# A change to a kernel

A Trainium2 kernel in Tile. Each change is traced through the code before it is run; then its result is given, and at the end why.

## The inputs

From the reference program:

~~~python
D_MODEL = 1024
BATCH = 1
SEQ = 512
DEPTH = 1
N_Q_HEADS = 16
N_KV_HEADS = 2
HEAD_DIM = 64
Q_PER_KV = N_Q_HEADS // N_KV_HEADS
WINDOW = 128
BLOCK = 128
ROPE_THETA = 500000.0
ROPE_DIM = HEAD_DIM // 4
ATTN_W = N_Q_HEADS * HEAD_DIM
KV_W = N_KV_HEADS * HEAD_DIM
CONV_CH = D_MODEL
CONV_WIDTH = 31
D_FF = 2816
PLE_DIM = 256
EPS = 1e-6
NEG_INF = -1e30
SPLIT_SIZES = (ATTN_W, KV_W, KV_W, 2 * CONV_CH, 2 * D_MODEL)
D_IN = sum(SPLIT_SIZES)
CHUNK = 64
MIX_WIDTH = D_MODEL
POOL_WIDTH = MIX_WIDTH // 2
POOL_WINDOWS = (2, 4, 8, 16)
POOL_GROUPS = len(POOL_WINDOWS)
POOL_GROUP_DIM = POOL_WIDTH // POOL_GROUPS
DN_WIDTH = MIX_WIDTH - POOL_WIDTH
DN_HEADS = 4
DN_HEAD_DIM = DN_WIDTH // DN_HEADS
CONV_K = 4
IN_COLS = POOL_WIDTH + 4 * DN_WIDTH + 2 * DN_HEADS
MEM_LEN = 256
XA_HEADS = 4
XA_HEAD_DIM = D_MODEL // XA_HEADS
D_FF_2 = 4 * D_MODEL
_drawn_inputs = setup_inputs
def setup_inputs(seed=0):
    out = dict(first_inputs(seed))
    for name, value in second_inputs(seed + 1).items():
        if name != "x":
            out[name + "_2"] = value
    return out
def setup_inputs(seed=0):
    import zlib
    import numpy as np
    out = dict(_drawn_inputs(seed))
    spreads = {}
    factors = {'q_norm': 8.0,
     'k_norm': 8.0,
     'sinks': 8.0,
     'dw_b': 4.417,
     'conv_ln_g': 2.899,
     'conv_ln_b': 8.0,
     'ffn2_norm': 2.922,
     'ple_gate_norm': 5.893,
     'a_log_2': 3.201,
     'dt_bias_2': 8.0,
     'dn_out_norm_g_2': 4.824,
     'norm_xattn_g_2': 8.0,
     'mem_norm_g_2': 8.0,
     'norm_mlp_g_2': 7.014}
    for name, (base, spread) in spreads.items():
        noise = np.random.default_rng([zlib.crc32(name.encode()), seed]).standard_normal(out[name].shape)
        drawn = base * np.exp(spread * noise) if base else spread * noise
        out[name] = __import__('jax').numpy.asarray(drawn.astype(out[name].dtype))
    for name, factor in factors.items():
        out[name] = (out[name] * factor).astype(out[name].dtype)
    return out
~~~

## The kernel

This version passes the check below. Parts that the changes do not touch are left out, as marked.

~~~python
import math
from contextlib import ExitStack
import numpy as np
import concourse.bass as bass
import concourse.tile as tile
from concourse import mybir
F32 = mybir.dt.float32
F32R = mybir.dt.float32r
AF = mybir.ActivationFunctionType
ALU = mybir.AluOpType
AX = mybir.AxisListType
P = 128
S = 512
D = 1024
ND = D // P
EPS = 1e-6
NEG = -1e30
VEC_COLS = [
    ("ffn1_norm", 8), ("mix_norm", 8), ("ffn2_norm", 8), ("ple_norm", 8), ("ple_gate_norm", 8),
    ("q_norm", 1), ("q_norm_r", 1), ("k_norm", 1), ("sinks", 16), ("dw_w", 31 * 8), ("dw_b", 8),
    ("conv_ln_g", 8), ("conv_ln_b", 8),
    ("norm_mix_g_2", 8), ("pool_scale_2", 4), ("conv_w_2", 48), ("a_log_2", 16), ("dt_bias_2", 16),
# ... lines 23 to 29 left out
NVEC = _o
CST_COLS = [
# ... lines 32 to 38 left out
NCST = _o
MIX_ORDER = [0, 1]
# ... lines 41 to 43 left out
XA_ORDER = [("w_xk_2", m) for m in range(3)]
for _h in range(4):
    for _m in (2 * _h, 2 * _h + 1):
        XA_ORDER.append(("w_xq_2", _m))
        if 3 + _m < 8:
            XA_ORDER.append(("w_xk_2", 3 + _m))
    XA_ORDER += [("w_xv_2", 2 * _h), ("w_xv_2", 2 * _h + 1)]
def unit_plan():
    plan = []
    def add(name, ids, nb=8):
        for i in ids:
            plan.append((name, i, nb))
    def ffn(tag):
        for lo, hi in ((0, 8), (8, 16), (16, 22)):
            for j in range(lo, hi):
                add(tag + "_wgu", [j, 22 + j])
            add(tag + "_wdown" + str(lo // 8), range(8), hi - lo)
    ffn("ffn1")
    add("w_in", [8, 9])
    for c in range(8):
# ... lines 64 to 68 left out
    add("w_out", range(8))
    ffn("ffn2")
    add("ple_proj", range(8), 2)
    add("ple_gate_w", range(8))
# ... lines 73 to 86 left out
class Kern:
    def __init__(self, ctx, tc, a, out, plan):
        self.tc, self.nc, self.a, self.out = tc, tc.nc, a, out
        nc = self.nc
        pool = lambda n, **k: ctx.enter_context(tc.tile_pool(name=n, **k))
        self.pc = pool("cst", bufs=1)
        self.pb = pool("big", bufs=1)
        self.pt = pool("tmp", bufs=1)
        self.pw = pool("wts", bufs=1)
        self.dr = pool("dram", bufs=1, space=bass.MemoryType.DRAM)
        self.ps = pool("psum", bufs=1, space=bass.MemoryType.PSUM)
        self.n = 0
        self.plan, self.pos = plan, 0
        self.staged, self.split_ = {}, {}
        self.bg = []
    def nm(self, s):
        self.n += 1
        return f"{s}_{self.n}"
    def big(self, s, dt=F32):
        return self.pb.tile([P, 8, S], dt, tag="b16", name=self.nm(s), bufs=5)
    def c5(self, s, bufs=10):
        return self.pm.tile([P, 542], F32, tag="c5", name=self.nm(s), bufs=bufs)
    def t2(self, s, dt=F32, cols=S, tag="t2", bufs=6):
        pool = self.pm if tag == "qs" else self.pt
        return pool.tile([P, cols], dt, tag=tag, name=self.nm(s), bufs=bufs)
    def mm(self):
        return self.ps.tile([P, S], F32, tag="mm", name=self.nm("mm"), bufs=self.MM)
    def pbig(self):
        return self.pq.tile([P, 2 * S], F32, tag="pbig", name=self.nm("pbig"), bufs=2)
    def pd(self):
        return self.pq.tile([P, S], F32, tag="pd", name=self.nm("pd"), bufs=4)
    def phase(self, name):
        ctx = ExitStack()
        self.pm = ctx.enter_context(self.tc.tile_pool(name=name, bufs=1))
        self.pq = ctx.enter_context(self.tc.tile_pool(name=name + "_ps", bufs=1, space=bass.MemoryType.PSUM))
        return ctx
    def sm(self):
        return self.ps.tile([P, S], F32, tag="sm", name=self.nm("sm"), bufs=4 - self.MM)
    def vcol(self, name, i=0, n=1):
        o = VOFF[name] + i
        return self.vec[:, o:o + n]
    def ccol(self, name, lo=0, n=None):
        o = COFF[name] + lo
        n = n if n is not None else dict(CST_COLS)[name]
        return self.cst[:, o:o + n]
    AHEAD_DMA, AHEAD_SPLIT, BOOST, MM = 4, 2, 400, 3
    def w_dma(self, i, parts=1):
        if i >= len(self.plan) or i in self.staged:
            return
        name, idx, nb = self.plan[i]
        st = self.pw.tile([P, nb * P], F32, tag="wst", name=self.nm("wst"), bufs=2)
        self.staged[i] = st
        n = nb * P // parts
        for p in range(parts):
            self.nc.sync.dma_start(st[:, p * n:p * n + n], self.a[name][idx][:, p * n:p * n + n])
    def w_split(self, i, parts=1):
        if i >= len(self.plan) or i in self.split_:
            return
        self.w_dma(i)
        nb = self.plan[i][2]
        st = self.staged[i]
        h = self.pw.tile([P, nb * P], F32R, tag="wh", name=self.nm("wh"), bufs=3)
        l = self.pw.tile([P, nb * P], F32R, tag="wl", name=self.nm("wl"), bufs=3)
        self.split_[i] = (h, l)
        n = nb * P // parts
        for p in range(parts):
            c = slice(p * n, p * n + n)
            self.nc.scalar.copy(h[:, c], st[:, c])
            self.nc.vector.tensor_tensor(out=l[:, c], in0=st[:, c], in1=h[:, c].bitcast(F32), op=ALU.subtract)
    def w_prefetch(self, n=None):
        for i in range(self.pos, self.pos + (n or self.AHEAD_SPLIT)):
            self.w_split(i)
        for i in range(self.pos, self.pos + self.AHEAD_DMA):
            self.w_dma(i)
    def w_get(self, name, idx):
        assert self.plan[self.pos][:2] == (name, idx), (self.plan[self.pos], name, idx)
        i = self.pos
        self.w_split(i)
        self.pos += 1
        self.staged.pop(i)
        return self.split_.pop(i)
    def tick(self):
        live = []
        for g in self.bg:
            try:
                next(g)
                live.append(g)
            except StopIteration:
                pass
        self.bg = live
    def drain(self):
        while self.bg:
            self.tick()
    def mark(self, label):
        pass
    def mm3(self, ps, h, l, xh, xl, first, last):
        mm = self.nc.tensor.matmul
        self.last_mm = mm(ps, h, xh, start=first, stop=False)
        mm(ps, h, xl, start=False, stop=False)
        mm(ps, l, xh, start=False, stop=last)
    def unit(self, name, idx, xs, evac, N=S, fill=0, mid=None):
        self.mark(f"{name}/{idx}")
        wh, wl = self.w_get(name, idx)
        ps = self.mm()
        nb = len(xs)
        for k, (xh, xl) in enumerate(xs):
            sl = slice(k * P, k * P + P)
            self.mm3(ps[:, :N], wh[:, sl], wl[:, sl], xh, xl, k == 0, k == nb - 1)
            if k == 0 and fill:
                self.take(fill, self.last_mm)
            if k == nb // 2 and mid:
                mid()
        with self.tc.high_priority(offset=self.BOOST):
            self.w_prefetch()
            evac(ps)
        self.tick()
    def group(self, entries, xs, part, drain=False, fill=0):
        begun = []
        for i, (name, m, evac) in enumerate(entries):
            self.mark(f"{name}/{m}")
            wh, wl = self.w_get(name, m)
            ps = self.mm()
            begun.append((wh, wl, ps, evac))
            for k in range(part):
                sl = slice(k * P, k * P + P)
                self.mm3(ps[:], wh[:, sl], wl[:, sl], *xs[k], k == 0, False)
                if k == 0 and fill:
                    self.take(fill, self.last_mm)
            with self.tc.high_priority(offset=self.BOOST):
                self.w_prefetch(max(1, min(self.AHEAD_SPLIT, 2 - i)))
            if drain:
                self.tick()
        if drain:
            self.drain()
        for wh, wl, ps, evac in begun:
            for k in range(part, len(xs)):
                sl = slice(k * P, k * P + P)
                self.mm3(ps[:], wh[:, sl], wl[:, sl], *xs[k], False, k == len(xs) - 1)
            with self.tc.high_priority(offset=self.BOOST):
                self.w_prefetch()
                evac(ps)
            if not drain:
                self.tick()
    def units(self, name, n, xs, first, part, evac, fill=0):
        if first:
            self.group([(name, m, lambda ps, m=m: evac(m, ps)) for m in range(first)], xs, part, True, fill)
        for m in range(first, n):
            self.unit(name, m, xs, lambda ps: evac(m, ps), fill=fill)
    def boost(self, n):
        return self.tc.high_priority(offset=n)
    def split(self, h, l, src, col=None):
        nc = self.nc
        if col is None:
            nc.scalar.copy(h, src)
            nc.vector.tensor_tensor(out=l, in0=src, in1=h.bitcast(F32), op=ALU.subtract)
        else:
            nc.scalar.activation(h, src, AF.Copy, scale=col)
            nc.vector.scalar_tensor_tensor(out=l, in0=src, scalar=col, in1=h.bitcast(F32),
                                           op0=ALU.mult, op1=ALU.subtract)
    def rsqrt(self, ps, n, out, N=S, after=None):
        nc = self.nc
        lnv, r0, v = self.t2("lnv")[:, :N], self.t2("r0")[:, :N], self.t2("rv")[:, :N]
        ln = nc.scalar.activation(lnv, ps, AF.Ln, scale=1.0 / n, bias=self.ccol("eps"))
        if after is not None:
            self.preload("natural_log_exp_and_others", after, ln)
        nc.vector.tensor_scalar(out=v, in0=ps, scalar1=1.0 / n, scalar2=EPS, op0=ALU.mult, op1=ALU.add)
        nc.scalar.activation(r0, lnv, AF.Exp, scale=-0.5)
        nc.scalar.square(lnv, r0)
        nc.vector.scalar_tensor_tensor(out=v, in0=v, scalar=-0.5, in1=lnv, op0=ALU.mult, op1=ALU.mult)
        nc.vector.scalar_tensor_tensor(out=out, in0=v, scalar=1.5, in1=r0, op0=ALU.add, op1=ALU.mult)
    def small(self, s, n=16):
        return self.pm.tile([P, n], F32, tag=s, name=self.nm(s))
    def rsqrt_small(self, v, out, tag, after=None):
        nc = self.nc
        n = v.shape[-1]
        lnv, r0 = (self.small(tag + k, n) for k in ("ln", "r0"))
        ln = nc.scalar.activation(lnv[:], v, AF.Ln)
        if after is not None:
            self.preload("natural_log_exp_and_others", after, ln)
        nc.scalar.activation(r0[:], lnv[:], AF.Exp, scale=-0.5)
        nc.vector.tensor_tensor(out=lnv[:], in0=r0[:], in1=r0[:], op=ALU.mult)
        nc.vector.scalar_tensor_tensor(out=lnv[:], in0=v, scalar=-0.5, in1=lnv[:], op0=ALU.mult, op1=ALU.mult)
        nc.vector.scalar_tensor_tensor(out=out, in0=lnv[:], scalar=1.5, in1=r0[:], op0=ALU.add, op1=ALU.mult)
    def preload(self, table, after, before):
        ld = self.nc.scalar.preload_act_table_set(table)
        self.order(ld, after)
        self.order(before, ld)
    def order(self, later, earlier):
        self.tc.add_manual_dep(
            later.ins, earlier.ins.name,
            mybir.DependencyInfo(mybir.DependencyClass.NoSync, mybir.DependencyReason.DATA),
            reason="order")
    def feed(self, acc, x, last, N=S):
        nc = self.nc
        if not acc:
            pool = self.pt if acc is self.acc else self.pm
            acc.append(pool.tile([P, S], F32, tag="ss", name=self.nm("ss"))[:, :N])
            self.last_sq = nc.scalar.square(acc[0], x)
            return
        sq = self.t2("sq")[:, :N]
        self.last_sq = nc.scalar.square(sq, x)
        nc.vector.tensor_tensor(out=acc[0], in0=acc[0], in1=sq, op=ALU.add)
    def norm_R(self, acc, n=D, N=S, ps=None, after=None):
        R = self.t2("R", tag="R", bufs=2)
        ps = ps or self.sm()
        self.nc.tensor.matmul(ps[:, :N], self.ccol("ones"), acc[0], start=True, stop=True)
        self.rsqrt(ps[:, :N], n, R[:, :N], N, after=after or self.last_sq)
        return R
    def norm_chunk(self, m, gname, last):
        x = self.x[:, m, :]
        self.feed(self.acc, x, last)
        if gname is not None:
            self.split(self.xh[:, m, :], self.xl[:, m, :], x, self.vcol(gname, m))
    def new_xhl(self, operand=True):
        if operand:
            self.xh, self.xl = self.big("xh", F32R), self.big("xl", F32R)
        self.acc = []
    def xs(self):
        return [(self.xh[:, k, :], self.xl[:, k, :]) for k in range(ND)]
    def resid(self, m, ps, scale, gname, last_pass):
        x = self.x[:, m, :]
        self.nc.vector.scalar_tensor_tensor(out=x, in0=ps[:], scalar=scale, in1=x, op0=ALU.mult, op1=ALU.add)
        if last_pass:
            if m == 0:
                self.new_xhl(gname is not None)
            self.norm_chunk(m, gname, m == ND - 1)
    def lazy_R(self, acc, **k):
        st = []
        def get():
            if not st:
                st.append(self.norm_R(acc, **k))
            return st[0]
        return get
    def scaled(self, ps, R, tag="t2", bufs=6, N=S):
        t = self.t2("z", tag=tag, bufs=bufs)
        self.nc.vector.tensor_tensor(out=t[:, :N], in0=ps[:, :N], in1=R[:, :N], op=ALU.mult)
        return t
    def load(self, g0):
        nc = self.nc
        self.cst = self.pc.tile([P, NCST], F32, tag="cst", name="cst")
        self.vec = self.pc.tile([P, NVEC], F32, tag="vec", name="vec")
        self.x = self.big("x")
        nc.scalar.dma_start(self.vec[:], self.a["vec"])
        nc.sync.dma_start(self.x[:, 0, :], self.a["xT"][:, 0, :])
        self.w_dma(0, 4)
        for k in range(1, ND):
            nc.sync.dma_start(self.x[:, k, :], self.a["xT"][:, k, :])
        self.w_dma(1)
        nc.sync.dma_start(self.cst[:], self.a["cst"])
        self.new_xhl()
        self.w_split(0, 4)
        for k in range(ND):
            self.split(self.xh[:, k, :], self.xl[:, k, :], self.x[:, k, :], self.vcol(g0, k))
        self.w_split(1)
        for k in range(ND):
            self.feed(self.acc, self.x[:, k, :], k == ND - 1)
    def ffn(self, tag, gnext):
        nc = self.nc
        getR = self.lazy_R(self.acc)
        xs = self.xs()
        for lo, hi in ((0, 8), (8, 16), (16, 22)):
            n = hi - lo
            hh, hl = self.big("hh", F32R), self.big("hl", F32R)
            for j in range(n):
                s = self.t2("s")
                def ev_g(ps):
                    R = getR()
                    t = self.t2("t")
                    nc.vector.tensor_tensor(out=t[:], in0=ps[:], in1=R[:], op=ALU.mult)
                    nc.scalar.activation(s[:], t[:], AF.Silu)
                def ev_u(ps):
                    R = getR()
                    t = self.t2("t")
                    nc.vector.tensor_tensor(out=t[:], in0=ps[:], in1=R[:], op=ALU.mult)
                    nc.vector.tensor_tensor(out=s[:], in0=s[:], in1=t[:], op=ALU.mult)
                    self.split(hh[:, j, :], hl[:, j, :], s[:])
                late = []
                first = lo + j == 0
                self.unit(tag + "_wgu", lo + j, xs, late.append if first else ev_g)
                self.unit(tag + "_wgu", 22 + lo + j, xs, lambda ps: ([ev_g(p) for p in late], ev_u(ps)))
            hs = [(hh[:, k, :], hl[:, k, :]) for k in range(n)]
            for m in range(ND):
                self.unit(f"{tag}_wdown{lo // 8}", m, hs,
                          lambda ps: self.resid(m, ps, 0.5, gnext, hi == 22))
    def spill_x(self):
        self.xd = self.dr.tile([P, 8, S], F32, tag="xd", name="xd")
        for k in range(ND):
            self.nc.sync.dma_start(self.xd[:, k, :], self.x[:, k, :])
    def reload_x(self):
        self.x = self.big("x")
        for k in range(ND):
            self.nc.sync.dma_start(self.x[:, k, :], self.xd[:, k, :])
    def qk_chain(self, src, gname, done):
        nc = self.nc
        sq = self.t2("sq")
        nc.scalar.square(sq[:], src[:])
        yield
        ps = self.pd()
        nc.tensor.matmul(ps[:], self.ccol("bd64"), sq[:], start=True, stop=True)
        r = self.t2("qr")
        self.rsqrt(ps[:], 64, r[:])
        nc.vector.scalar_tensor_tensor(out=src[:], in0=src[:], scalar=self.vcol(gname), in1=r[:],
                                       op0=ALU.mult, op1=ALU.mult)
        sh = self.t2("sh")
        nc.vector.stream_shuffle(sh[:], src[:], [(i ^ 8) if i < 16 else i for i in range(32)])
        nc.gpsimd.tensor_tensor(out=src[:], in0=src[:], in1=self.ccol("ropec"), op=ALU.mult)
        nc.gpsimd.tensor_tensor(out=sh[:], in0=sh[:], in1=self.ccol("ropes"), op=ALU.mult)
        yield
        nc.vector.tensor_tensor(out=src[:], in0=src[:], in1=sh[:], op=ALU.add)
        yield from done(src)
    def rope_tables(self, a):
        nc = self.nc
        self.rcg, self.rsg = a[:, 0, :], a[:, 1, :]
        nc.gpsimd.tensor_scalar(out=self.rcg, in0=self.ccol("ropec"), scalar1=self.vcol("q_norm"),
                                scalar2=None, op0=ALU.mult)
        nc.gpsimd.tensor_scalar(out=self.rsg, in0=self.ccol("ropes"), scalar1=self.vcol("q_norm_r"),
                                scalar2=None, op0=ALU.mult)
    def q_chain(self, c, ps):
        nc = self.nc
        tt = nc.vector.tensor_tensor
        src, sh = self.t2("qf", tag="qs", bufs=4), self.t2("sh")
        nc.scalar.copy(src[:], ps[:])
        nc.vector.stream_shuffle(sh[:], src[:], [(i ^ 8) if i < 16 else i for i in range(32)])
        rot = self.t2("rot")
        tt(out=rot[:], in0=src[:], in1=self.rcg, op=ALU.mult)
# ... lines 412 to 415 left out
        ps = self.pd()
        sq = self.t2("sq")
        for n in range(4):
            blk = slice(n * P, n * P + P)
            nc.tensor.transpose(ps[:, blk], src[:, blk], self.ccol("ident"))
        self.last_sq = nc.scalar.square(sq[:], ps[:])
        sums = self.q2[:, 16 * (c // 2):16 * (c // 2) + 16].rearrange("p (n h) -> p n h", n=4)
        nc.vector.tensor_reduce(sums[:, :, 2 * (c % 2):2 * (c % 2) + 2],
# ... lines 424 to 426 left out
    def q_scales(self, grp):
        nc = self.nc
        v, r = self.small("qv"), self.small(f"qsc{grp}")
        nc.vector.tensor_scalar(out=v[:], in0=self.q2[:, 16 * grp:16 * grp + 16], scalar1=1.0 / 64, scalar2=EPS,
                                op0=ALU.mult, op1=ALU.add)
        self.rsqrt_small(v[:], r[:], "q", self.last_sq)
        nc.vector.tensor_scalar(out=r[:], in0=r[:], scalar1=0.125, scalar2=None, op0=ALU.mult)
        self.q_r[grp] = r
    def k_done(self, kf):
        nc = self.nc
        ks = self.t2("ks")
        nc.sync.dma_start(ks[0:64, :], kf[64:128, :])
        nc.sync.dma_start(ks[64:128, :], kf[0:64, :])
        for g in range(2):
            for par in range(2):
                h, l = self.kph[:, g, par, :], self.kpl[:, g, par, :]
                self.split(h, l, (kf if g == par else ks)[:], self.ccol("half", par, 1))
            yield
    def v_chain(self, vT):
        nc = self.nc
        nc.gpsimd.memset(self.vpad[:], 0.0)
        yield
        ps = self.pd()
        for b in range(4):
            nc.tensor.transpose(ps[:, b * P:(b + 1) * P], vT[:, b * P:(b + 1) * P], self.ccol("ident"))
        psv = ps[:].rearrange("p (b g d) -> p b g d", b=4, g=2)
        for g in range(2):
            for par in range(2):
                nc.scalar.copy(self.vpad[:, :, g, par, par * 64:par * 64 + 64], psv[:, :, g, :])
    def attn_a(self, grp, b):
        nc = self.nc
        g = grp // 2
        k0 = max(b - 1, 0) * P
        mask = self.ccol("amask", 0 if b == 0 else 256, 256)
        s = self.pm.tile([P, 4, 256], F32, tag="s", name=self.nm("s"), bufs=2)
        st = self.pm.tile([P, 20], F32, tag="st", name=self.nm("st"), bufs=3)
        mx, nm, sm, es, rc = (st[:, 4 * i:4 * i + 4] for i in range(5))
        for hf in range(2):
            ps = self.pd()
# ... lines 466 to 486 left out
        for j in range(4):
            if j < self.NORM_ACT:
                nc.scalar.activation(s[:, j, :], s[:, j, :], AF.Copy, scale=rc[:, j:j + 1])
            else:
                nc.vector.tensor_scalar(out=s[:, j, :], in0=s[:, j, :], scalar1=rc[:, j:j + 1],
                                        scalar2=None, op0=ALU.mult)
        return s
    NORM_ACT = 2
    def attn_b(self, s):
        nc = self.nc
        pt = self.pm.tile([P, 2, 2, 2, P], F32, tag="pt", name=self.nm("pt"), bufs=1)
        for kb in range(2):
            ps = self.pd()
            for j in range(4):
                nc.tensor.transpose(ps[:, j * P:j * P + P], s[:, j, kb * P:kb * P + P], self.ccol("ident"))
            nc.scalar.copy(pt[:, kb].rearrange("p b c d -> p (b c d)"), ps[:])
        return pt
    def attn_c(self, grp, b, pt):
# ... lines 505 to 507 left out
        ps = self.sm()
# ... lines 509 to 517 left out
    def attention(self):
        steps = [(grp, b) for grp in range(4) for b in range(4)]
        live = []
        while steps or live:
            for e in live:
                e[0] += 1
# ... lines 524 to 527 left out
            live = [e for e in live if e[0] < 3]
            if steps and steps[0][0] in self.q_r:
                live.append([0, steps[0], self.attn_a(*steps.pop(0))])
            yield
    def conv_taps(self, c):
        nc = self.nc
        u, y = self.u.pop(c), self.c5("y")[:, :S]
        w = lambda j: self.vcol("dw_w", c * 31 + j, 1)
        pool = c in self.POOL_CONV
        eng = nc.gpsimd if pool else nc.vector
        yield eng.tensor_scalar(out=y, in0=u[:, 30:542], scalar1=w(30), scalar2=self.vcol("dw_b", c),
                                op0=ALU.mult, op1=ALU.add)
        for j in range(30):
            if pool:
# ... lines 542 to 544 left out
                yield r
            else:
                yield eng.scalar_tensor_tensor(out=y, in0=u[:, j:j + S], scalar=w(j), in1=y,
                                               op0=ALU.mult, op1=ALU.add)
        self.y[c] = y
        if len(self.y) == 2:
            self.s1 = self.t2("s1", tag="qs", bufs=4)
            first = next(k for k in self.y if k != c)
            self.nc.gpsimd.tensor_tensor(out=self.s1[:], in0=self.y[first], in1=y, op=ALU.add)
        elif len(self.y) > 2:
            self.nc.gpsimd.tensor_tensor(out=self.s1[:], in0=self.s1[:], in1=y, op=ALU.add)
    def conv_fill(self, chunks):
        for c in chunks:
            while c not in self.u:
                yield None
            yield from self.conv_taps(c)
    def take(self, counts, dep):
        for fill, n in zip(self.fill, counts):
            for _ in range(n):
                r = next(fill, None)
                if r is None:
                    break
                if dep is not None:
                    self.order(r, dep)
    def layer_norm(self):
        nc = self.nc
        ps = self.pd()
# ... lines 572 to 575 left out
        for c in range(ND):
            y = self.y[c]
            nc.vector.tensor_tensor(out=y, in0=y, in1=mu[:], op=ALU.subtract)
            if c == 0:
                nc.scalar.square(ss[:], y)
            else:
                sq = self.t2("sq")
                last = nc.scalar.square(sq[:], y)
                nc.vector.tensor_tensor(out=ss[:], in0=ss[:], in1=sq[:], op=ALU.add)
        for _ in range(self.LN_WAIT):
            yield
        ps = self.pd()
        nc.tensor.matmul(ps[:], self.ccol("ones"), ss[:], start=True, stop=True)
        R = self.t2("Rl", tag="R", bufs=2)
        self.rsqrt(ps[:], D, R[:], after=last)
        self.ch, self.cl = self.big("ch", F32R), self.big("cl", F32R)
        for c in range(ND):
# ... lines 593 to 597 left out
    def normed(self, gname, R):
        nc = self.nc
        h, l = self.big("xnh", F32R), self.big("xnl", F32R)
        for k in range(ND):
            t = self.t2("xn")
            nc.vector.scalar_tensor_tensor(out=t[:], in0=self.x[:, k, :], scalar=self.vcol(gname, k), in1=R[:],
                                           op0=ALU.mult, op1=ALU.mult)
            self.split(h[:, k, :], l[:, k, :], t[:])
        return [(h[:, k, :], l[:, k, :]) for k in range(ND)]
    def mix(self, gnext):
        nc = self.nc
        ctx = self.phase("mixp")
        self.spill_x()
        getR = self.lazy_R(self.acc)
        xs = self.xs()
        self.kph = self.pm.tile([P, 2, 2, S], F32R, tag="kph", name="kph")
        self.kpl = self.pm.tile([P, 2, 2, S], F32R, tag="kpl", name="kpl")
        self.vpad = self.pm.tile([P, 4, 2, 2, P], F32, tag="vpad", name="vpad")
# ... lines 616 to 625 left out
        self.fill = [self.conv_fill([c for c in range(ND) if (c in self.POOL_CONV) == p]) for p in (False, True)]
        F = self.FILL
        for c in range(ND):
            t = self.t2("tcb", tag="qs", bufs=4)
            def ev_cb(ps):
                z = ps if c else self.scaled(ps, getR())
                nc.scalar.activation(t[:], z[:], AF.Tanh, scale=0.5)
            def ev_ca(ps):
                z = ps if c else self.scaled(ps, getR())
                u = self.u[c] = self.c5("u")
                nc.vector.memset(u[:, :30], 0.0)
                nc.vector.scalar_tensor_tensor(out=u[:, 30:542], in0=t[:], scalar=1.0, in1=z[:],
                                               op0=ALU.add, op1=ALU.mult)
# ... lines 639 to 645 left out
        tgd = self.dr.tile([P, 8, S], F32, tag="tgd", name="tgd")
        for i in MIX_ORDER:
            def ev_gb(ps):
                t = self.t2("gb")
                nc.scalar.activation(t[:], ps[:], AF.Tanh, scale=0.5)
                nc.sync.dma_start(tgd[:, i - 34, :], t[:])
# ... lines 652 to 662 left out
        def ev_a(m, ps):
            nc.vector.scalar_tensor_tensor(out=a[:, m, :], in0=a[:, m, :], scalar=1.0, in1=ps[:],
                                           op0=ALU.add, op1=ALU.mult)
# ... lines 666 to 669 left out
        def ev_c(m):
            def ev(ps):
                tg = self.t2("tg", tag="qs", bufs=4)
                nc.sync.dma_start(tg[:], tgd[:, m, :])
                nc.vector.scalar_tensor_tensor(out=tg[:], in0=tg[:], scalar=1.0, in1=ps[:],
                                               op0=ALU.add, op1=ALU.mult)
                nc.vector.tensor_tensor(out=tg[:], in0=tg[:], in1=a[:, m, :], op=ALU.add)
                self.split(mh[:, m, :], ml[:, m, :], tg[:])
            return ev
# ... lines 679 to 685 left out
    LN_WAIT = 6
    LN_AT, POOL_CONV, FILL = 6, (0, 3, 6), ((5, 3), (0, 2), (6, 1), (7, 0), (5, 0))
    def ple(self, gnext):
        nc = self.nc
        ctx = self.phase("plep")
        pr = self.pm.tile([P, 2, S], F32, tag="pr", name="pr")
        ph = self.pm.tile([P, 2, S], F32R, tag="ph", name="ph")
        pl = self.pm.tile([P, 2, S], F32R, tag="pl", name="pl")
# ... lines 694 to 696 left out
        es, acc, getR = [], [], self.lazy_R(self.acc)
        for m in range(ND):
            def ev(ps):
                e = self.c5("e", 8)[:, :S]
                (nc.vector.tensor_copy if m > 4 else nc.scalar.copy)(e, ps[:])
                self.feed(acc, e, m == ND - 1)
                es.append(e)
            self.unit("ple_proj", m, [(ph[:, k, :], pl[:, k, :]) for k in range(2)], ev)
        getE, xs = self.lazy_R(acc, ps=self.pd()), self.xs()
        for m in range(ND):
            def ev2(ps):
                RE, R = getE(), getR()
# ... lines 709 to 721 left out
    def bc(self, col, n):
        return col.rearrange("p (a c) -> p a c", c=1).to_broadcast([P, n, P])
    def msk(self, name):
        return self.ccol(name).rearrange("p (a c) -> p a c", a=1).to_broadcast([P, 4, P])
    def dn(self, s):
        return self.pm.tile([P, 4, P], F32, tag=s, name=self.nm(s), bufs=4)
# ... lines 728 to 732 left out
        ps = self.sm()
# ... lines 734 to 761 left out
        ps = self.sm()
# ... lines 763 to 770 left out
    def conv4(self, raw, ch, out):
        nc = self.nc
        w = lambda j: self.vcol("conv_w_2", ch * 4 + j, 1)
        nc.scalar.activation(out, raw[:, 3:515], AF.Copy, scale=w(3))
        for j in range(3):
            nc.vector.scalar_tensor_tensor(out=out, in0=raw[:, j:j + S], scalar=w(j), in1=out,
                                           op0=ALU.mult, op1=ALU.add)
    def token_squares(self, chunk, j):
        nc = self.nc
        yield
        ps = self.pd()
        sq = self.t2("sq")
        for n in range(4):
            blk = slice(n * P, n * P + P)
            nc.tensor.transpose(ps[:, blk], chunk[:, blk], self.ccol("ident"))
        for n in range(4):
            blk = slice(n * P, n * P + P)
            self.last_sq = nc.scalar.activation(
                sq[:, blk], ps[:, blk], AF.Square, accum_out=self.qk2[:, j + 4 * n:j + 4 * n + 1])
    def dn_scales(self):
        tt = self.nc.vector.tensor_tensor
        v, r = (self.pm.tile([P, 32], F32, tag=t, name=t) for t in ("qkv", "qkr"))
# ... lines 793 to 802 left out
    def dn_chunk(self, n, st):
        nc = self.nc
        tt = nc.vector.tensor_tensor
        mm, tr = nc.tensor.matmul, nc.tensor.transpose
# ... lines 807 to 821 left out
        ps = self.pd()
# ... lines 823 to 827 left out
        ps = self.pd()
# ... lines 829 to 834 left out
        T = self.pm.tile([P, 4, P // 2], F32, tag="T", name=self.nm("T"), bufs=4)
        ps = self.pd()
# ... lines 837 to 841 left out
        ps = self.pd()
# ... lines 843 to 850 left out
        H = P // 2
        def halves(t, l, odd):
            w = 1 << l
            return t.rearrange("p (b two w) -> p b two w", two=2, w=w)[:, :, odd, :]
        def packed(t, l):
            return t.rearrange("p (b w) -> p b w", w=1 << l)
        def a1_evac(ps, l):
            for h in range(4):
                stt(out=halves(A1[:, h, :], l, 0), in0=packed(ps[:, h * H:h * H + H], l), scalar=col(self.g_br, h),
                    in1=halves(lvl(l), l, 0), op0=ALU.mult, op1=ALU.mult)
        ps = self.pd()
# ... lines 862 to 869 left out
        ps = self.pd()
# ... lines 871 to 875 left out
        def keys():
            ps = self.pd()
            for h in range(4):
                tr(ps[:, hs(h)], kT(h), ident)
            st["kd"], st["w"] = self.dn("kd"), self.kq[:, 0:4, blk]
            for h in range(4):
                nc.scalar.activation(st["w"][:, h, :], ps[:, hs(h)], AF.Copy, scale=col(self.g_bg, h))
            for h in range(4):
                nc.scalar.activation(st["kd"][:, h, :], ps[:, hs(h)], AF.Copy, scale=col(self.g_kd, h))
        def values():
            ps = self.pd()
            for h in range(4):
                tr(ps[:, hs(h)], self.vz[:, h, blk], ident)
            st["u"] = self.vz[:, 0:4, blk]
            for h in range(4):
                nc.scalar.activation(st["u"][:, h, :], ps[:, hs(h)], AF.Copy, scale=col(self.g_beta, h))
# ... lines 892 to 913 left out
        ps = self.pd()
# ... lines 915 to 917 left out
        ps = self.pd()
# ... lines 919 to 923 left out
    def dn_scan(self, sts):
        nc = self.nc
        mm = nc.tensor.matmul
        r3 = lambda t: t.rearrange("p (h c) -> p h c", h=4)
        hs = lambda h: slice(h * P, h * P + P)
        St = self.pm.tile([P, 4, P], F32, tag="St", name="St")
# ... lines 930 to 959 left out
    def dn_out(self, n, po):
# ... lines 961 to 964 left out
        sc = self.pm.tile([P, 12], F32, tag="osc", name=self.nm("osc"), bufs=2)
# ... lines 966 to 978 left out
        ps = self.pd()
# ... lines 980 to 985 left out
    def pool_chunk(self, g, raw):
# ... lines 987 to 996 left out
        ct = self.pm.tile([P, 16], F32, tag="pct", name=self.nm("pct"))
# ... lines 998 to 1003 left out
        ps = self.pd()
        nc.tensor.matmul(ps[:], self.wpool[:, g * P:g * P + P], t[:], start=True, stop=True)
        self.split(self.yp[:, g, :], self.yp[:, 4 + g, :], ps[:], self.vcol("pool_scale_2", g))
    def mix2(self, gnext):
        nc = self.nc
        ctx = self.phase("mix2p")
        self.spill_x()
        getR = self.lazy_R(self.acc)
        xs = self.xs()
        self.lvl = self.pm.tile([P, 7 * P], F32, tag="lvl", name="lvl")
# ... lines 1014 to 1018 left out
        def raw(ps, pad):
            t = self.c5("raw", 4)
            nc.gpsimd.memset(t[:, :pad], 0.0)
            nc.vector.tensor_tensor(out=t[:, pad:pad + S], in0=ps[:], in1=getR()[:], op=ALU.mult)
            return t
        self.yp = self.big("yp", F32R)
        def ev_u(g):
            return lambda ps: self.bg.append(self.pool_chunk(g, raw(ps, 16)))
        self.group([("w_in_2", 20, lambda ps: self.bg.append(self.gates(self.scaled(ps, getR())))),
# ... lines 1028 to 1031 left out
            def ev_z(ps):
                z = self.vz[:, 4 + h, :]
                nc.vector.tensor_tensor(out=z, in0=ps[:], in1=getR()[:], op=ALU.mult)
                nc.scalar.activation(z, z, AF.Silu)
                nc.vector.tensor_scalar(out=z, in0=z, scalar1=self.vcol("dn_out_norm_g_2"), scalar2=None,
                                        op0=ALU.mult)
# ... lines 1038 to 1041 left out
        def staggered():
            self.dn_scales()
            live = []
            while chunks or live:
                if chunks:
                    live.append(chunks.pop(0))
                live = [g for g in live if self.alive(g)]
                yield
        for base, ch0, dst, off in ((8, 4, self.kq, 0), (4, 0, self.kq, 4), (12, 8, self.vz, 0)):
            for h in range(4):
                def ev(ps):
                    c = dst[:, off + h, :]
                    self.conv4(raw(ps, 3), ch0 + h, c)
                    nc.scalar.activation(c, c, AF.Silu)
                    if dst is self.kq:
                        self.bg.append(self.token_squares(c, h + 4 * off))
                self.unit("w_in_2", base + h, xs, ev)
            if off == 4:
                self.bg.append(staggered())
        self.yd = self.big("yd", F32R)
        self.bg.append(self.dn_scan(sts))
        self.reload_x()
        ys = [(self.yp[:, k, :], self.yp[:, 4 + k, :]) for k in range(4)]
        for m in range(ND):
            while len(self.ready) < 2:
                self.tick()
            self.unit("w_out_20", m, ys, lambda ps: self.resid(m, ps, 1.0, None, False))
        self.drain()
        ys = [(self.yd[:, k, :], self.yd[:, 4 + k, :]) for k in range(4)]
        self.bg.append(self.mem_prep())
        for m in range(ND):
            self.unit("w_out_21", m, ys, lambda ps: self.resid(m, ps, 1.0, gnext, True))
        ctx.close()
    def alive(self, g):
        try:
            next(g)
            return True
        except StopIteration:
            return False
    def xhead(self, h):
        nc = self.nc
        qh, ql = (t[:, 2 * h:2 * h + 2, :] for t in (self.oh, self.ol))
        s = self.pm.tile([P, 4, 256], F32, tag="xs", name=self.nm("xs"), bufs=2)
        for hf in range(2):
# ... lines 1086 to 1092 left out
            st = self.pm.tile([P, 6], F32, tag="xst", name=self.nm("xst"), bufs=4)
            nm, sm, rc = (st[:, 2 * i:2 * i + 2] for i in range(3))
            p2 = ps[:].rearrange("p (a c) -> p a c", a=2)
            nc.vector.tensor_reduce(nm, p2, axis=AX.X, op=ALU.max, negate=True)
# ... lines 1097 to 1106 left out
        pth = self.pm.tile([P, 2, S], F32R, tag="pth", name=self.nm("pth"), bufs=1)
        ptl = self.pm.tile([P, 2, S], F32R, tag="ptl", name=self.nm("ptl"), bufs=1)
# ... lines 1109 to 1121 left out
    def mem_prep(self):
        nc = self.nc
        M = 256
        mem = self.big("mem", F32R)[:].rearrange("p c (h t) -> p h c t", h=2)
        macc, raw = self.pm.tile([P, M], F32, tag="msum", name="msum"), []
        for i in range(4):
            raw.append(self.c5("memr", 4)[:, :S].rearrange("p (k t) -> p k t", k=2))
            nc.sync.dma_start(raw[i], self.a["memT"][:, 2 * i:2 * i + 2, :])
        for k in range(ND):
            with self.tc.high_priority(offset=self.BOOST):
                src = raw[k // 2][:, k % 2, :]
                sq = self.pm.tile([P, M], F32, tag="msq", name=self.nm("msq"))[:]
                nc.gpsimd.tensor_tensor(out=macc[:] if k == 0 else sq, in0=src, in1=src, op=ALU.mult)
                if k:
                    nc.gpsimd.tensor_tensor(out=macc[:], in0=macc[:], in1=sq, op=ALU.add)
# ... lines 1137 to 1140 left out
        for _ in range(0):
            yield
        self.mem = ops, self.norm_R([macc[:]], N=M, after=self.last_sq)
    last_mm = None
    mem = None
    def xa(self, gnext):
        nc = self.nc
        ctx = self.phase("xap")
        xacc, xs = self.acc, self.xs()
        self.spill_x()
        M = 256
        if self.mem is None:
            self.bg.append(self.mem_prep())
            self.drain()
        ms, RM = self.mem
        self.xk = self.pm.tile([P, 2, 8, M], F32R, tag="xk", name="xk")
        self.xv = self.pm.tile([P, 2, 2, D], F32R, tag="xv", name="xv")
        def v_tr(m, t):
            yield
            ps = self.pd()
            for mb in range(2):
                nc.tensor.transpose(ps[:, mb * P:mb * P + P], t[:, mb * P:mb * P + P], self.ccol("ident"))
            self.split(self.xv[:, 0, :, m * P:m * P + P], self.xv[:, 1, :, m * P:m * P + P],
                       ps[:, :M].rearrange("p (a c) -> p a c", a=2))
        getR = self.lazy_R(xacc)
        self.oh, self.ol = self.big("oh", F32R), self.big("ol", F32R)
        for name, m in XA_ORDER:
            def ev_k(ps):
                t = self.scaled(ps, RM, N=M)
                self.split(self.xk[:, 0, m, :], self.xk[:, 1, m, :], t[:, :M])
            def ev_q(ps):
                t = self.scaled(ps, getR())
                self.split(self.oh[:, m, :], self.ol[:, m, :], t[:])
            def ev_v(ps):
                self.bg.append(v_tr(m, self.scaled(ps, RM, N=M)))
            if name == "w_xq_2":
                self.unit(name, m, xs, ev_q)
            else:
                self.unit(name, m, ms, ev_k if name == "w_xk_2" else ev_v, N=M)
            if name == "w_xv_2" and m % 2 == 0:
                self.bg.append(self.xhead(m // 2))
        self.reload_x()
        os_ = [(self.oh[:, k, :], self.ol[:, k, :]) for k in range(ND)]
        self.units("w_xo_2", ND, os_, self.FIRST_XO, 6,
                   lambda m, ps: self.resid(m, ps, 1.0, gnext, True))
        ctx.close()
    FIRST_XO = 3
    def mlp(self):
        nc = self.nc
        getR = self.lazy_R(self.acc)
        xs = self.xs()
        for s in range(4):
            hh, hl = self.big("hh", F32R), self.big("hl", F32R)
            for j in range(8):
                def ev(ps):
                    t = self.t2("t")
                    nc.vector.scalar_tensor_tensor(out=t[:], in0=ps[:], scalar=0.0, in1=getR()[:],
                                                   op0=ALU.max, op1=ALU.mult)
                    nc.scalar.square(t[:], t[:])
                    self.split(hh[:, j, :], hl[:, j, :], t[:])
                self.unit("w_up_2", 8 * s + j, xs, ev)
            hs = [(hh[:, k, :], hl[:, k, :]) for k in range(8)]
            for m in range(ND - (s == 3)):
                self.unit(f"w_down_2{s}", m, hs, lambda ps: self.resid(m, ps, 1.0, None, s == 3))
                if s == 3:
                    x = self.x[:, m, :]
                    nc.scalar.activation(x, x, AF.Copy, scale=self.vcol("final_norm_g_2", m))
        self.final(hs)
    def final(self, hs):
# ... lines 1210 to 1212 left out
        H = S // 2
        half = [slice(0, H), slice(H, S)]
        ps, rs = [self.mm()[:, :H] for _ in half], [self.sm()[:, :H], self.mm()[:, :H]]
        sqs = [self.t2("sq")[:, :H] for _ in half]
        def part(i, ks):
            for k in ks:
                sl = slice(k * P, k * P + P)
                self.mm3(ps[i], wh[:, sl], wl[:, sl], *(t[:, half[i]] for t in hs[k]), k == 0, k == ND - 1)
        def ones(i, src, **k):
            nc.tensor.matmul(rs[i], self.ccol("ones"), src, **k)
        def chunk(i):
            x = self.x[:, ND - 1, half[i]]
            nc.vector.tensor_tensor(out=x, in0=ps[i], in1=x, op=ALU.add)
            self.last_sq = nc.scalar.square(sqs[i], x)
            nc.gpsimd.tensor_scalar(out=x, in0=x, scalar1=self.vcol("final_norm_g_2", ND - 1), scalar2=None,
                                    op0=ALU.mult)
        def norm(i):
            ones(i, sqs[i], start=False, stop=True)
            R = self.t2("R", tag="R", bufs=2)[:, :H]
            self.rsqrt(rs[i], D, R, H, after=None if i else self.last_sq)
            for m in range(ND):
                x = self.x[:, m, half[i]]
                (nc.gpsimd if m in self.OUT_POOL[i] else nc.vector).tensor_tensor(out=x, in0=x, in1=R, op=ALU.mult)
                if m % 2:
                    queue = nc.scalar if i and m % 4 == 3 else nc.sync
                    queue.dma_start(self.out[:, m - 1:m + 1, half[i]], self.x[:, m - 1:m + 1, half[i]])
        part(0, range(ND))
        chunk(0)
        part(1, range(2))
        for i in range(2):
            ones(i, self.acc[0][:, half[i]], start=True, stop=False)
        part(1, range(2, 4))
        norm(0)
        part(1, range(4, ND))
        chunk(1)
        norm(1)
    OUT_POOL = (2, 4, 6), (0, 5)
    def store_x(self):
        for k in range(ND):
            self.nc.sync.dma_start(self.out[:, k, :], self.x[:, k, :])
ALL = ("ffn1", "mix", "ffn2", "ple", "mix2", "xa", "mlp")
FIRST = ("ffn1_norm", "mix_norm", "ffn2_norm", "ple_gate_norm", "norm_mix_g_2", "norm_xattn_g_2",
         "norm_mlp_g_2")
def program(tc, a, out, stages=ALL, plan=None):
    plan = plan or unit_plan()
    gain = dict(zip(ALL, FIRST + (None,)))
    nxt = dict(zip(ALL, FIRST[1:] + (None,)))
    with ExitStack() as ctx:
        K = Kern(ctx, tc, a, out, plan)
        ctx.enter_context(tc.manual_schedule(engines={mybir.EngineType.PE}))
        K.load(gain[stages[0]])
        for s in stages:
            if s in ("ffn1", "ffn2"):
                K.ffn(s, nxt[s])
            elif s == "mlp":
                K.mlp()
            else:
                getattr(K, s)(nxt[s])
        if stages[-1] != "mlp":
            K.store_x()
def tile_w(w, k0=0, k1=None):
    w = w[k0:k1]
    k, m = w.shape
    return np.ascontiguousarray(
        w.reshape(k // P, P, m // P, P).transpose(2, 1, 0, 3).reshape(m // P, P, k))
def cols(v):
    return np.asarray(v).reshape(-1, P).T
def constants():
    c = {}
    f = np.float32
    i = np.arange(P)
    c["ident"] = np.eye(P, dtype=f)
    c["ones"] = np.ones((P, P), f)
    c["bd64"] = (i[:, None] // 64 == i[None] // 64).astype(f)
    qi, kj = i[:, None], np.arange(256)[None]
    m0 = np.where(kj <= qi, 0.0, NEG)
    m1 = np.where((kj > qi) & (kj <= qi + 128), 0.0, NEG)
    c["amask"] = np.concatenate([m0, m1], 1).astype(f)
# ... lines 1291 to 1302 left out
    for l in range(7):
        s = 1 << l
        j, r = i[:, None], i[None]
        lv.append(-((j // (2 * s) == r // (2 * s)) & (r % (2 * s) < s) & (j % (2 * s) >= s)).astype(f))
    lvl = np.ascontiguousarray(np.concatenate(lv, 1))
    t = np.arange(16)
# ... lines 1309 to 1312 left out
def layout(inp):
# ... lines 1314 to 1318 left out
    for t in ("ffn1", "ffn2"):
        a[t + "_wgu"] = tile_w(g[t + "_wgu"][0])
        for s, (lo, hi) in enumerate(((0, 8), (8, 16), (16, 22))):
            a[f"{t}_wdown{s}"] = tile_w(g[t + "_wdown"][0], lo * P, hi * P)
    for n in ("w_in", "attn_proj", "conv_proj", "w_out", "ple_proj", "ple_gate_w", "w_xk_2", "w_xv_2",
              "w_xq_2", "w_xo_2", "w_up_2"):
# ... lines 1325 to 1348 left out
    for n in ("a_log_2", "dt_bias_2"):
        v[n] = np.broadcast_to(np.tile(g[n][0], 4), (P, 16))
    a["vec"] = np.ascontiguousarray(np.concatenate([v[n] for n, _ in VEC_COLS], 1))
    a["cst"], a["lvl"] = constants()
    return a
def kernel(**inputs):
    import concourse.bacc as bacc
    from concourse.bass_utils import run_bass_kernel_spmd
    arrays = layout(inputs)
    nc = bacc.Bacc("TRN2", target_bir_lowering=False, num_devices=1)
    a = {k: nc.dram_tensor(k, v.shape, mybir.dt.from_np(v.dtype), kind="ExternalInput").ap()
         for k, v in arrays.items()}
    out = nc.dram_tensor("out", (P, ND, S), F32, kind="ExternalOutput").ap()
    with tile.TileContext(nc) as tc:
        program(tc, a, out)
    r = run_bass_kernel_spmd(nc, [arrays], core_ids=[0])
# ... lines 1365 to 1367 left out
~~~

## The check

Each version is built for the chip and then run in the instruction-level simulator with its race detector on. The run must end, and the outputs must be finite and agree with the reference within bounds. A version can fail by a data race, a semaphore race, a deadlock, NaN or inf, wrong values, a read of memory that it has not written, or a refusal by the build. The simulator fills memory that was never written with NaN and refuses most reads of bytes that still belong to an earlier tile. Tile gives a tile its slot at its first write; tiles of one tag take their slots in the order in which the code first writes them, while other ready work may be reordered; a deadlock over slots is found when the kernel is built.

## Change 1, to the kernel above

~~~diff
--- before.py
+++ after.py
@@ -111,8 +111,6 @@
         return pool.tile([P, cols], dt, tag=tag, name=self.nm(s), bufs=bufs)
     def mm(self):
         return self.ps.tile([P, S], F32, tag="mm", name=self.nm("mm"), bufs=self.MM)
-    def pbig(self):
-        return self.pq.tile([P, 2 * S], F32, tag="pbig", name=self.nm("pbig"), bufs=2)
     def pd(self):
         return self.pq.tile([P, S], F32, tag="pd", name=self.nm("pd"), bufs=4)
     def phase(self, name):
@@ -151,8 +149,9 @@
         n = nb * P // parts
         for p in range(parts):
             c = slice(p * n, p * n + n)
-            self.nc.scalar.copy(h[:, c], st[:, c])
+            r = self.nc.scalar.copy(h[:, c], st[:, c])
             self.nc.vector.tensor_tensor(out=l[:, c], in0=st[:, c], in1=h[:, c].bitcast(F32), op=ALU.subtract)
+        return r
     def w_prefetch(self, n=None):
         for i in range(self.pos, self.pos + (n or self.AHEAD_SPLIT)):
             self.w_split(i)
@@ -184,10 +183,10 @@
         self.last_mm = mm(ps, h, xh, start=first, stop=False)
         mm(ps, h, xl, start=False, stop=False)
         mm(ps, l, xh, start=False, stop=last)
-    def unit(self, name, idx, xs, evac, N=S, fill=0, mid=None):
+    def unit(self, name, idx, xs, evac, N=S, fill=0, mid=None, ps=None):
         self.mark(f"{name}/{idx}")
         wh, wl = self.w_get(name, idx)
-        ps = self.mm()
+        ps = ps or self.mm()
         nb = len(xs)
         for k, (xh, xl) in enumerate(xs):
             sl = slice(k * P, k * P + P)
@@ -232,8 +231,6 @@
             self.group([(name, m, lambda ps, m=m: evac(m, ps)) for m in range(first)], xs, part, True, fill)
         for m in range(first, n):
             self.unit(name, m, xs, lambda ps: evac(m, ps), fill=fill)
-    def boost(self, n):
-        return self.tc.high_priority(offset=n)
     def split(self, h, l, src, col=None):
         nc = self.nc
         if col is None:
@@ -326,22 +323,26 @@
         self.cst = self.pc.tile([P, NCST], F32, tag="cst", name="cst")
         self.vec = self.pc.tile([P, NVEC], F32, tag="vec", name="vec")
         self.x = self.big("x")
-        nc.scalar.dma_start(self.vec[:], self.a["vec"])
+        nc.scalar.preload_act_table_set("natural_log_exp_and_others")
+        nc.scalar.dma_start(self.vec[:, :ND], self.a["vec"][:, :ND])
         nc.sync.dma_start(self.x[:, 0, :], self.a["xT"][:, 0, :])
         self.w_dma(0, 4)
         for k in range(1, ND):
             nc.sync.dma_start(self.x[:, k, :], self.a["xT"][:, k, :])
-        self.w_dma(1)
+        self.w_dma(1, 4)
         nc.sync.dma_start(self.cst[:], self.a["cst"])
+        nc.sync.dma_start(self.vec[:, ND:], self.a["vec"][:, ND:])
         self.new_xhl()
         self.w_split(0, 4)
         for k in range(ND):
             self.split(self.xh[:, k, :], self.xl[:, k, :], self.x[:, k, :], self.vcol(g0, k))
-        self.w_split(1)
+        last = self.w_split(1, 4)
         for k in range(ND):
             self.feed(self.acc, self.x[:, k, :], k == ND - 1)
-    def ffn(self, tag, gnext):
-        nc = self.nc
+            self.order(self.last_sq, last)
+    def ffn(self, tag, gnext, early=False):
+        nc = self.nc
+        ctx, held = self.phase(tag + "p"), []
         getR = self.lazy_R(self.acc)
         xs = self.xs()
         for lo, hi in ((0, 8), (8, 16), (16, 22)):
@@ -360,14 +361,22 @@
                     nc.vector.tensor_tensor(out=t[:], in0=ps[:], in1=R[:], op=ALU.mult)
                     nc.vector.tensor_tensor(out=s[:], in0=s[:], in1=t[:], op=ALU.mult)
                     self.split(hh[:, j, :], hl[:, j, :], s[:])
-                late = []
-                first = lo + j == 0
-                self.unit(tag + "_wgu", lo + j, xs, late.append if first else ev_g)
-                self.unit(tag + "_wgu", 22 + lo + j, xs, lambda ps: ([ev_g(p) for p in late], ev_u(ps)))
+                if early and lo + j == 0:
+                    held = []
+                    self.unit(tag + "_wgu", 0, xs, lambda ps: held.append((ev_g, ps)), ps=self.pd())
+                    self.unit(tag + "_wgu", 22, xs, lambda ps: held.append((ev_u, ps)), ps=self.pd())
+                    continue
+                mid = getR if held else None
+                self.unit(tag + "_wgu", lo + j, xs, ev_g, mid=mid)
+                while held:
+                    ev, ps = held.pop(0)
+                    ev(ps)
+                self.unit(tag + "_wgu", 22 + lo + j, xs, ev_u)
             hs = [(hh[:, k, :], hl[:, k, :]) for k in range(n)]
             for m in range(ND):
                 self.unit(f"{tag}_wdown{lo // 8}", m, hs,
                           lambda ps: self.resid(m, ps, 0.5, gnext, hi == 22))
+        ctx.close()
     def spill_x(self):
         self.xd = self.dr.tile([P, 8, S], F32, tag="xd", name="xd")
         for k in range(ND):
@@ -1263,7 +1272,7 @@
         K.load(gain[stages[0]])
         for s in stages:
             if s in ("ffn1", "ffn2"):
-                K.ffn(s, nxt[s])
+                K.ffn(s, nxt[s], s == stages[0])
             elif s == "mlp":
                 K.mlp()
             else:
~~~

### Trace

1. Hunks in order.
 - `pbig` removed: a helper of tag "pbig" in the phase PSUM pool.
 - `w_split` keeps `r`, its last ACT copy, and returns it.
 - `unit` gains `ps=None`; `ps = ps or self.mm()` chooses the bank.
 - `boost` removed.
 - `load`: ACT table preload; `vec` DMA cut into columns `:ND` (scalar queue) and `ND:` (sync queue, after `cst`); weight unit 1 staged and split in 4 parts; the squares are ordered after `last`.
 - `ffn`: parameter `early`, a phase (pools `pm`, `pq`), list `held`. For lo + j == 0 with `early`, the two units go to `pd` banks and their evacuations are deferred past `continue`. `mid` is `getR`; `late` is gone.
 - `program`: passes `s == stages[0]`, true for "ffn1" only.

2. Removed helpers. The printed code uses `self.BOOST` with `tc.high_priority` and never `self.boost(`; no printed line calls `pbig`. Some bodies are left out (dn_chunk, xhead, attn_a among them), and nothing is assumed of them.

3. `w_split` return. Could `last` be None? It is, if `i in self.split_`. In `load` only `w_split(0, 4)` has run before, so 1 is absent and `r` is the fourth copy. With nb = 8, n = 1024 // 4 = 256, and the parts cover 0:256 to 768:1024. The DMA parts match.

4. `vec` halves. `vcol(g0, k)` for "ffn1_norm" has offset 0 and width 8, so k = 0..7 reads columns 0..7, which the first DMA writes. Columns from 8 on are written by the second DMA, `self.vec[:, ND:]`, traced before any later reader such as `vcol("mix_norm", m)`. The halves are disjoint and together cover NVEC. Tile orders each reader behind its writer.

5. The added order edges: `self.order(self.last_sq, last)` for k = 0..7. Both ends are ScalarE instructions. Is there a cycle? The copy of unit 1 needs its staging DMA, which needs a `wst` slot, and a `wh` slot; bufs=2 and bufs=3 hold units 0 and 1. The squares depend on x. No path leads from a square back to that copy.

6. PSUM space. Pool `ps` holds mm × 3 and sm × 1, since `bufs=4 - self.MM`: 4 banks. `pd` has bufs=4, one 2 KiB bank each. The sum is 8, the number the Trainium skill's PSUM page gives per partition. `ctx.close()` ends the phase before `mix` opens its own.

7. Order of weights. `unit_plan` adds `[j, 22 + j]`, so entries run 0, 22, 1, 23. The code calls `unit` with 0, 22 and then, at j = 1, with 1 and 23. The assert in `w_get` holds.

8. First trips of the PE order. Unit 0 runs 24 matmuls into a `pd` bank, unit 22 into a second one; their lambdas only append to `held`. At j = 1 `held` has 2 entries, so `mid=getR`. In unit 1 at k = 4, `norm_R` issues its ones matmul into the `sm` bank, a different bank from the open `mm` group, so its start flag cannot clear that group's bits. Its input `acc[0]` comes from the squares of step 5, which do not wait for unit 1. The two `pd` tiles stay live with two slots still free. No wait cycle appears here.

9. What do the deferred functions see when they run? At j = 0, `ev_g` and `ev_u` are defined inside `ffn` and read `s`, `j`, `hh`, `hl` as variables of the enclosing call; no default argument binds them. `held.append((ev_g, ps))` stores the function and the bank, not the values of `s` and `j`. Then `continue` starts the trip j = 1, which executes `s = self.t2("s")` and rebinds `s`.

10. Trip j = 1 by hand. Unit 1 runs its own `ev_g`: s becomes silu(gate1·R), in the j = 1 tile. Then `while held` pops the j = 0 `ev_g`: `nc.scalar.activation(s[:], t[:], AF.Silu)` writes silu(gate0·R) over that same tile. The popped `ev_u` multiplies it by up0·R and runs `self.split(hh[:, j, :], hl[:, j, :], s[:])` with j = 1. Unit 23 then multiplies the same s by up1·R and splits into chunk 1 again. Tile orders these accesses, so there is no race; the value in chunk 1 is wrong, and gate1 is lost.

11. Does anything else write `hh[:, 0, :]`? Trips j = 2..7 write chunks 2..7 with their own immediate evacuations; the last is j = 7. Thus chunks 1 to 7 are written and chunk 0 of `hh` and of `hl` has no writer. In the earlier code the deferred gate was run inside the same trip, by the lambda of unit 22 while j was still 0, so the late binding was harmless there; the new `continue` moves it across the rebinding.

12. The read. `hs = [(hh[:, k, :], hl[:, k, :]) for k in range(n)]` includes k = 0. The first `wdown0` unit, m = 0, issues `self.mm3(...)` with `xh = hh[:, 0, :]` as its first moving operand. What do those bytes hold? Tag "b16" has bufs=5, and the first five tiles are x, xh, xl, hh, hl, so both hidden tiles take slots nothing used before. The bytes were never written, and the simulator's fill there is NaN. `hh` has its slot through the chunk 1 write, so the build has no reason to wait for ever.

13. Remaining places. For `ffn2`, `early` is False and `held` is empty, so `mid` is None and every evacuation is immediate. The unused j = 0 tile `s` is never written and takes no slot. The later passes 8–16 and 16–22 of `ffn1` are sound in themselves.

14. Weighing. The certain fault on every schedule is the read of chunk 0 by the first `ffn1_wdown0` matmul: those bytes have no writer. It is met before the mixed-up value in chunk 1 could show as a finite difference, since both feed the same sum. NaN in x would be the consequence if the read itself were let through, so E is the second possibility. The forecast is a failure by reading memory never written.

Verdict before the run: it reads memory that it has not written, or goes out of bounds (chance of passing: 3 in 100).

### Result

The version read memory that it had not written, or went out of bounds.

~~~text
RuntimeError: Attempt to read data for sbuf tensor hh_18_166 (id: 25) accessed memory that's uninitialized
~~~

## Trying a fix

Steps 9 to 12 found this fault. `hh_18` in the message is the eighteenth name from `nm`, the `hh` of the first `ffn1` pass, whose chunk 0 has no writer. The deferred `ev_g` and `ev_u` must keep the `s` and `j` of their own trip.

~~~diff
--- before.py
+++ after.py
@@ -351,10 +351,10 @@
             for j in range(n):
                 s = self.t2("s")
-                def ev_g(ps):
+                def ev_g(ps, s=s):
                     R = getR()
                     t = self.t2("t")
                     nc.vector.tensor_tensor(out=t[:], in0=ps[:], in1=R[:], op=ALU.mult)
                     nc.scalar.activation(s[:], t[:], AF.Silu)
-                def ev_u(ps):
+                def ev_u(ps, s=s, j=j):
                     R = getR()
                     t = self.t2("t")
~~~

The held pair now fills its own `s` and splits into chunk 0, while units 1 and 23 keep theirs, so all chunks have a writer. `held` empties before `hh` and `hl` are rebound. Two `s` tiles are live together, with one `t` at a time, within the six slots of "t2". PSUM stays at 8 banks. The remaining risk is a later fault, such as the phase whose `pm` pool holds no tile. Chance of passing: 88 in 100.

The patched version passed the check.

The pass confirms that binding `s` and `j` restores the missing writer and bears out the empty `pm` pool; it was not run on a chip. The two changed lines ran together, so the run proves neither alone; by the code, `j=j` gives chunk 0 its writer, and `s=s` keeps the values of the two trips apart. The patch cures the fault and gives up no part of the change. "one `t` at a time" is not assured: the code does not hold back the next `t`, and `lnv`, `r0`, `rv` and `sq` share tag "t2".

## Why change 1 failed

The rule is Python's late binding, seen in the code: a nested function reads the enclosing call's variables when it runs, not when it is stored. A default argument binds the value at definition. The functions for the earlier kernel's `late` list were run inside their own trip, so the names still held the right values. `hh` and `hl` need no binding, because `held` empties within the first pass.

A chip would give wrong values (not run): chunk 0 would feed leftover bytes into the matmul, and chunk 1 would be wrong.

The trace in hindsight. Steps 9 to 12 decided it, and they hold. The same two bindings also remove the second fault of step 10, the mixed value in chunk 1: the patched version's outputs agree with the reference.

Step 2 left open whether omitted bodies call `pbig` or `boost`. The patched version passes with both removed, which settles that, together with the bank total of step 6 and the missing wait cycle of steps 5 and 8.

To carry over. When a change defers a locally defined evacuation function past the loop trip that defined it, list each name it reads from the enclosing call and check which are rebound before it runs. Then check that every chunk the later loop reads still has a writer.
